# A change to a kernel

A Trainium2 kernel in Tile. Each change is traced through the code before it is run; then its result is given, and at the end why.

## The inputs

From the reference program:

~~~python
D_MODEL = 2048
BATCH = 1
SEQ = 256
DEPTH = 1
CHUNK = 64
SUB_CHUNK = 16
CONV_WIDTH = 4
GDN_HEAD_DIM = 128
GDN_HEADS = D_MODEL // (2 * GDN_HEAD_DIM)
GDN_WIDTH = GDN_HEADS * GDN_HEAD_DIM
HGRN_HEAD_DIM = 128
HGRN_VALUE_DIM = 128
HGRN_HEADS = D_MODEL // (2 * HGRN_VALUE_DIM)
HGRN_WIDTH = HGRN_HEADS * HGRN_HEAD_DIM
HGRN_V_WIDTH = HGRN_HEADS * HGRN_VALUE_DIM
D_MIX = GDN_WIDTH + HGRN_V_WIDTH
IN_PROJ_WIDTH = 4 * GDN_WIDTH + 2 * GDN_HEADS + 2 * HGRN_WIDTH + 2 * HGRN_V_WIDTH
D_FF = 4 * D_MODEL
NORM_EPS = 1e-6
L2_EPS = 1e-6
kernel_name = 'hybrid_gdn_hgrn2_block'
_drawn_inputs = setup_inputs
def setup_inputs(seed: int = 0) -> dict:
    key = jax.random.key(seed)
    ks = jax.random.split(key, 16)
    f32 = jnp.float32
    x = jax.random.normal(ks[0], (BATCH, SEQ, D_MODEL), f32)
    w_in = jax.random.normal(ks[1], (DEPTH, D_MODEL, IN_PROJ_WIDTH), f32) * D_MODEL ** -0.5
    conv_w = jax.random.normal(ks[2], (DEPTH, CONV_WIDTH, 3 * GDN_WIDTH), f32) * CONV_WIDTH ** -0.5
    gdn_a_log = jnp.log(jax.random.uniform(ks[3], (DEPTH, GDN_HEADS), f32, 1.0, 16.0))
    dt = jnp.exp(jax.random.uniform(ks[4], (DEPTH, GDN_HEADS), f32, np.log(1e-3), np.log(1e-1)))
    gdn_dt_bias = dt + jnp.log(-jnp.expm1(-dt))
    gdn_norm_w = 1.0 + 0.02 * jax.random.normal(ks[5], (DEPTH, GDN_HEAD_DIM), f32)
    hgrn_lb_logits = 0.1 * jax.random.normal(ks[6], (DEPTH + 1, HGRN_WIDTH), f32)
    hgrn_norm_w = 1.0 + 0.02 * jax.random.normal(ks[7], (DEPTH, HGRN_VALUE_DIM), f32)
    w_out = jax.random.normal(ks[8], (DEPTH, D_MIX, D_MODEL), f32) * D_MIX ** -0.5
    norm_mix_w = 1.0 + 0.02 * jax.random.normal(ks[9], (DEPTH, D_MODEL), f32)
    norm_ffn_w = 1.0 + 0.02 * jax.random.normal(ks[10], (DEPTH, D_MODEL), f32)
    w_ff1 = jax.random.normal(ks[11], (DEPTH, D_MODEL, D_FF), f32) * D_MODEL ** -0.5
    w_ff2 = jax.random.normal(ks[12], (DEPTH, D_FF, D_MODEL), f32) * D_FF ** -0.5
    norm_final_w = 1.0 + 0.02 * jax.random.normal(ks[13], (D_MODEL,), f32)
    return {'x': x, 'w_in': w_in, 'conv_w': conv_w, 'gdn_a_log': gdn_a_log,
            'gdn_dt_bias': gdn_dt_bias, 'gdn_norm_w': gdn_norm_w, 'hgrn_lb_logits': hgrn_lb_logits,
            'hgrn_norm_w': hgrn_norm_w, 'w_out': w_out, 'norm_mix_w': norm_mix_w,
            'norm_ffn_w': norm_ffn_w, 'w_ff1': w_ff1, 'w_ff2': w_ff2, 'norm_final_w': norm_final_w}
def setup_inputs(seed=0):
    import zlib
    import numpy as np
    out = dict(_drawn_inputs(seed))
    spreads = {}
    factors = {'gdn_norm_w': 20.925,
     'hgrn_lb_logits': 8.0,
     'hgrn_norm_w': 22.84,
     'norm_mix_w': 3.188,
     'norm_ffn_w': 12.027,
     'norm_final_w': 7.697}
    for name, (base, spread) in spreads.items():
        noise = np.random.default_rng([zlib.crc32(name.encode()), seed]).standard_normal(out[name].shape)
        drawn = base * np.exp(spread * noise) if base else spread * noise
        out[name] = jnp.asarray(drawn.astype(out[name].dtype))
    for name, factor in factors.items():
        out[name] = (out[name] * factor).astype(out[name].dtype)
    return out
~~~

## The kernel

This version passes the check below. Parts that the changes do not touch are left out, as marked.

~~~python
from contextlib import ExitStack
import concourse.bass as bass
import concourse.tile as tile
from concourse import mybir
from concourse._compat import with_exitstack
F32 = mybir.dt.float32
F32R = mybir.dt.float32r
AF = mybir.ActivationFunctionType
ALU = mybir.AluOpType
AX = mybir.AxisListType
PSUM = bass.MemoryType.PSUM
DRAM = bass.MemoryType.DRAM
P = 128
T = 256
D = 2048
KT = D // P
DFF = 8192
NH = 8
CH = 64
EPS = 1e-6
NKEEP = 130
LEVELS = (32, 16, 8, 4, 2)
NL = len(LEVELS)
NM = NL + 1
_CONST_COLS = {}
def _constants():
# ... lines 27 to 29 left out
    same = (i // CH) == (j // CH)
# ... lines 31 to 54 left out
    }
    at, cols = 0, []
    for name, v in parts.items():
        _CONST_COLS[name] = (at, at + v.shape[1])
        at += v.shape[1]
        cols.append(np.asarray(v, np.float32))
    return np.ascontiguousarray(np.concatenate(cols, 1))
RB, UB, MXB = 2, 1, 2
SOLVE_AT, INVERT_AT = 9, 7
@with_exitstack
def hybrid_block(ctx: ExitStack, tc: tile.TileContext, x, xt, w_in, w_ab, params, w_out, w_ff1, w_ff2,
                 norm_final_w, consts, out):
    nc = tc.nc
    PE, ACT, DVE, POOL, SP = nc.tensor, nc.scalar, nc.vector, nc.gpsimd, nc.sync
    def view(ap, off, dims):
        return bass.AP(ap.tensor, ap.offset + off, [list(ap.ap[0])] + [list(d) for d in dims])
    nc.scalar.preload_act_table_set("natural_log_exp_and_others")
    cpool = ctx.enter_context(tc.tile_pool(name="cpool", bufs=1))
    wpool = ctx.enter_context(tc.tile_pool(name="wpool", bufs=3))
    spool = ctx.enter_context(tc.tile_pool(name="spool", bufs=3))
    bpool = ctx.enter_context(tc.tile_pool(name="bpool", bufs=1))
    dpool = ctx.enter_context(tc.tile_pool(name="dpool", bufs=1, space=DRAM))
    psA = ctx.enter_context(tc.tile_pool(name="psA", bufs=4, space=PSUM))
    yctx = ExitStack()
    hpool = yctx.enter_context(tc.tile_pool(name="hpool", bufs=1))
    ypool = yctx.enter_context(tc.tile_pool(name="ypool", bufs=1))
    NYA = 12
    yTa = ypool.tile([P, NYA, 2 * T], F32R, tag="yT", name="yTa")
    mctx = ExitStack()
    mp = mctx.enter_context(tc.tile_pool(name="mp", bufs=1))
    psM = mctx.enter_context(tc.tile_pool(name="psM", bufs=MXB, space=PSUM))
    def wtile():
        return wpool.tile([P, 2048], F32, tag="w", name="w")
    def acc_a():
        return psA.tile([P, 512], F32, tag="acc", name="acc")
    def mx(name):
        return psM.tile([P, 512], F32, tag="mx", name=name)
    def sv(name):
        return psM.tile([P, 512], F32, tag="sv", name=name, bufs=4 - MXB)
    def split(w, n, hi=None, lo=None, pieces=1, eng=DVE):
        if hi is None:
            hi = spool.tile([P, n], F32R, tag="hi", name="hi")
            lo = spool.tile([P, n], F32R, tag="lo", name="lo")
        if pieces == 1:
            ACT.copy(hi, w)
            eng.tensor_tensor(out=lo, in0=w, in1=hi.bitcast(F32), op=ALU.subtract)
        else:
            for i in range(pieces):
                s = slice(i * n // pieces, (i + 1) * n // pieces)
                split(w[:, s], None, hi[:, s], lo[:, s], eng=eng)
        return hi, lo
    big = hpool.tile([P, 2 * D], F32, tag="h", name="big")
    x3 = big.rearrange("p (k t) -> p k t", k=KT)
    cst = cpool.tile([P, NKEEP], F32, tag="cst", name="cst")
    cst_a = mp.tile([P, consts.shape[1] - NKEEP], F32, tag="cst", name="cst_a")
    prm = cpool.tile([P, NPARAM], F32, tag="prm", name="prm")
    w_first = [wtile() for _ in range(2)]
    ACT.dma_start(prm, params)
    def load(eng, dst, src, pieces):
        for a, b in pieces:
            eng.append((dst[:, a:b], src[:, a:b]))
# ... lines 116 to 122 left out
    wab = mp.tile([P, KT, 16], F32, tag="Xt", name="wab")
    def C(name):
        a, b = _CONST_COLS[name]
        return cst[:, a:b] if b <= NKEEP else cst_a[:, a - NKEEP:b - NKEEP]
# ... lines 127 to 130 left out
    xT = bpool.tile([P, KT, 2 * T], F32R, tag="xT", name="xT")
    rB = cpool.tile([P, T], F32, tag="rB", name="rB")
    junk = mp.tile([P, 1024], F32, tag="big", name="junk")
    sums = mp.tile([P, 1024], F32, tag="u", name="sums")
    def to_T(dst, k, pt, wcol):
        ACT.activation(dst[:, k, 0:T], pt, AF.Copy, scale=wcol)
        DVE.scalar_tensor_tensor(out=dst[:, k, T:2 * T], in0=pt, scalar=wcol,
                                 in1=dst[:, k, 0:T].bitcast(F32), op0=ALU.mult, op1=ALU.subtract)
# ... lines 139 to 144 left out
    ones_r = cpool.tile([P, P], F32R, tag="ones_r", name="ones_r")
    def squares(c, after):
        t = junk if c else sums
        DVE.tensor_copy(t[:, 0:1], after)
        ACT.activation(t, big[:, c * 1024:(c + 1) * 1024], AF.Square)
        if c:
            DVE.tensor_tensor(out=sums, in0=sums, in1=junk, op=ALU.add)
        if c == 3:
            DVE.tensor_copy(ones_r[:, 0:1], after)
            DVE.tensor_copy(ones_r, ones)
    def row_scales():
        for n in (512, 256):
            DVE.tensor_tensor(out=sums[:, 0:n], in0=sums[:, 0:n], in1=sums[:, n:2 * n], op=ALU.add)
        prb = mx("prb")
        PE.matmul(prb[:, 0:T], lhsT=ones, rhs=sums[:, 0:T], start=True, stop=True)
        ACT.activation(rB, prb[:, 0:T], AF.Ln, bias=eps, scale=1.0 / D)
        ACT.activation(rB, rB, AF.Exp, scale=-0.5)
    par = cpool.tile([P, 6, NH], F32, tag="par", name="par")
    lb, oml = par[:, 0, :], par[:, 1, :]
    gnw = cpool.tile([P, 2], F32, tag="gnw", name="gnw")
    def sigmoid_parts(u, r, n):
        ACT.activation(u, r, AF.Abs)
        ACT.activation(u, u, AF.Exp, scale=-1.0)
        ACT.activation(u, u, AF.Ln, bias=1.0)
    def parameters():
        l0, l1 = cols[:, 34:42], cols[:, 42:50]
        DVE.tensor_tensor(out=par[:, 2, :], in0=l0, in1=l1, op=ALU.max)
        DVE.tensor_tensor(out=par[:, 3, :], in0=l0, in1=par[:, 2, :], op=ALU.subtract)
        DVE.tensor_tensor(out=par[:, 4, :], in0=l1, in1=par[:, 2, :], op=ALU.subtract)
        ACT.activation(par[:, 3:5, :], par[:, 3:5, :], AF.Exp)
        DVE.tensor_tensor(out=par[:, 5, :], in0=par[:, 3, :], in1=par[:, 4, :], op=ALU.add)
        DVE.reciprocal(par[:, 5, :], par[:, 5, :])
        DVE.tensor_tensor(out=lb, in0=par[:, 3, :], in1=par[:, 5, :], op=ALU.mult)
        DVE.tensor_scalar(oml, lb, -1.0, 1.0, ALU.mult, ALU.add)
        DVE.tensor_scalar(gnw[:, 0:1], cols[:, 32:33], float(P) ** -0.5, None, ALU.mult)
        DVE.tensor_copy(gnw[:, 1:2], cols[:, 33:34])
    gate = cpool.tile([P, 2, 16], F32, tag="gate", name="gate")
    nsc = cpool.tile([P, 6, NH], F32, tag="nsc", name="nsc")
    def gates():
        ab = spool.tile([P, KT, 2, 16], F32R, tag="hi", name="ab")
# ... lines 185 to 189 left out
        abt = mp.tile([32, 2 * T], F32, tag="fsq2", name="abt")
# ... lines 191 to 198 left out
        raw = mp.tile([P, 2, 16], F32, tag="raw", name="raw")
        u = mp.tile([P, 2, 16], F32, tag="gu", name="gu")
# ... lines 201 to 205 left out
        ea = mp.tile([P, NH], F32, tag="ea", name="ea")
        ACT.activation(ea, hp[:, 0, :], AF.Exp)
        sp = mp.tile([P, 2, NH], F32, tag="sp", name="sp")
# ... lines 209 to 216 left out
        def red(n, *terms):
            for i, (m, g) in enumerate(terms):
                PE.matmul(pn[:, n * NH:(n + 1) * NH], lhsT=m, rhs=g, start=(i == 0), stop=(i == len(terms) - 1))
# ... lines 220 to 229 left out
        gr = mp.tile([NH, T], F32, tag="fsq1", name="gr")
# ... lines 231 to 233 left out
    def project(base, hd, chunk, dsts):
# ... lines 235 to 268 left out
        for g in range(2):
            lot = mp.tile([P, T], F32, tag="lot", name="lot", bufs=2)
# ... lines 271 to 276 left out
    NRING = 12
    PA0 = big[:, 0:5 * 768].rearrange("p (n a t) -> p n a t", n=5, a=2)
    PA1 = mp.tile([P, 3, 2, 384], F32, tag="PA1", name="PA1")
    def PA(hd):
        return PA0[:, hd] if hd < 5 else PA1[:, hd - 5]
    V = mp.tile([P, NH, 2, P], F32, tag="V", name="V")
    SZ = mp.tile([P, NRING, T], F32, tag="SZ", name="SZ")
    scr_g = dpool.tile([NH, T], F32, tag="scr_g", name="scr_g")
    scr_a = dpool.tile([NH, 2, 4, 32, 32], F32, tag="scr_a", name="scr_a")
    HB = 16
    scr_x = dpool.tile([NH * 8, 2, HB * HB], F32, tag="scr_x", name="scr_x")
    def gdn_project(hd):
        pre = mp.tile([P, 4, T], F32, tag="gx", name="pre").rearrange("p a t -> p (a t)")[:, 0:3 * (T + 3)]
        pre = pre.rearrange("p (a t) -> p a t", a=3)
        R = mp.tile([P, 4, T], F32, tag="R", name="R", bufs=RB)
        POOL.memset(pre[:, :, 0:3], 0.0)
        project(0, hd, 0, (pre[:, 0, 3:], pre[:, 1, 3:]))
        project(0, hd, 1, (pre[:, 2, 3:], R[:, 3, :]))
        return pre, R
    def gdn_mix(hd, pre, R):
        for i in range(3):
            def wc(j):
                n = j * 24 + i * 8 + hd
                return cw[:, n:n + 1]
# ... lines 301 to 304 left out
        u = mp.tile([P, 4, T], F32, tag="u", name="u", bufs=UB)
# ... lines 306 to 315 left out
        shi = mp.tile([P, 2 * T], F32R, tag="Xn", name="shi")
        slo = mp.tile([P, 2 * T], F32R, tag="Yd", name="slo")
# ... lines 318 to 328 left out
        big2 = mp.tile([P, 1024], F32, tag="big", name="dt")
# ... lines 330 to 354 left out
    def yT(k, a, b):
        return yTa[:, k, a:b] if k < NYA else yTb[0][:, k - NYA, a:b]
    def finish_heads(h0, nh, po, sz, scale, bank):
        n = nh * T
        if h0 >= NYA and not yTb:
            yTb[0] = ypool.tile([P, 2 * NH - NYA, 2 * T], F32R, tag="yb", name="yTb")
        sq = mp.tile([P, n], F32, tag=f"fsq{nh}", name="fsq", bufs=1)
        ACT.activation(sq, po, AF.Square)
        pm = bank("pm")[:, 0:n]
        shi = mp.tile([P, n], F32R, tag="Xn" if nh == 2 else "sh", name="shi")
        slo = mp.tile([P, n], F32R, tag="Yd" if nh == 2 else "vv", name="slo")
# ... lines 366 to 375 left out
        hi, lo = src[:, hs:hs + nh, 0:T], src[:, hs:hs + nh, T:]
        split(yv, None, hi, lo)
    NB = 2 * NH
    def gdn_invert():
        X = mp.tile([P, HB, HB], F32, tag="X", name="X")
# ... lines 381 to 383 left out
        tmp = mp.tile([P, 64], F32, tag="Xt", name="Xt")
        POOL.affine_select(out=X, in_=X, compare_op=ALU.is_gt, fill=0.0, base=0, pattern=[[-1, HB], [1, HB]],
                           channel_multiplier=0)
        POOL.memset(view(X[:, 0, 0:1], 0, [[HB + 1, HB]]), 1.0)
        for j in range(HB - 1):
# ... lines 389 to 392 left out
            POOL.tensor_tensor(out=X[:, j + 1:, 0:ncol], in0=X[:, j + 1:, 0:ncol], in1=t3, op=ALU.subtract)
        POOL.affine_select(out=X, in_=X, compare_op=ALU.is_ge, fill=0.0, base=0, pattern=[[1, HB], [-1, HB]],
                           channel_multiplier=0)
        for n in range(2):
            POOL.dma_start(scr_x[:, n], X[64 * n:64 * n + 64].rearrange("p i m -> p (i m)"))
        Xq = mp.tile([P, NB, HB], F32, tag="Xt", name="Xq")
# ... lines 399 to 402 left out
    def gdn_solve(Xq):
        Xn = mp.tile([P, NB, 32], F32, tag="Xn", name="Xn")
        Yd = mp.tile([P, NB, 32], F32, tag="Yd", name="Yd")
# ... lines 406 to 415 left out
        Pm = mp.tile([P, NB, HB], F32, tag="Xt", name="Pm")
# ... lines 417 to 423 left out
        Y = ypool.tile([P, NB, P], F32, tag="yb", name="Y")
        XP = mp.tile([P, NB, 64], F32, tag="X", name="XP")
# ... lines 426 to 432 left out
        def amat(i, rows, c):
            hd, t = divmod(i, 2)
            return PA(hd)[rows, 1, t * T + c.start:t * T + c.stop]
        pP, pX = sv("pP"), sv("pX")
        Pn = Xn
        LH = [(64 * u, 64 * u + 32, slice(64 * u, 64 * u + 32), slice(64 * u + 32, 64 * u + 64)) for u in range(2)]
# ... lines 439 to 456 left out
            hs = slice(8 * half, 8 * half + 8)
            for n in range(8):
                i = 8 * half + n
                PE.matmul(pp[64:128, 64 * n:64 * n + 64], lhsT=amat(i, slice(0, 64), slice(64, 128)), rhs=X6[:, i, :],
                          start=True, stop=True, tile_position=(0, 64))
            ACT.activation(P6[64:128, hs].rearrange("p a m -> p (a m)"), pp[64:128, :], AF.Copy, scale=-1.0)
            for n in range(8):
                i = 8 * half + n
                PE.matmul(pp[0:64, 64 * n:64 * n + 64], lhsT=P6[64:128, i, :], rhs=Y[64:128, i, 64:128],
                          start=True, stop=True, tile_position=(64, 0))
            DVE.tensor_copy(Y[0:64, hs, 64:128], pp[0:64, :].rearrange("p (a m) -> p a m", m=64))
        for q in range(NH // 4):
            hs = slice(4 * q, 4 * q + 4)
            pw = sv("pw0")
            for n in range(4):
                hd = 4 * q + n
                PE.matmul(pw[:, n * P:(n + 1) * P], lhsT=Y[:, 2 * hd, :], rhs=V[:, hd, 0, :], start=True, stop=True)
            ACT.copy(V[:, hs, 0, :], pw.rearrange("p (a e) -> p a e", a=4))
            pr = sv("pr")
            for n in range(4):
                hd = 4 * q + n
                PE.matmul(pr[:, n * P:(n + 1) * P], lhsT=PA(hd)[:, 1, P:T], rhs=V[:, hd, 0, :], start=True, stop=True)
            DVE.tensor_tensor(out=V[:, hs, 1, :], in0=V[:, hs, 1, :], in1=pr.rearrange("p (a e) -> p a e", a=4),
                              op=ALU.subtract)
            pw = sv("pw1")
            for n in range(4):
                hd = 4 * q + n
                PE.matmul(pw[:, n * P:(n + 1) * P], lhsT=Y[:, 2 * hd + 1, :], rhs=V[:, hd, 1, :], start=True, stop=True)
            ACT.copy(V[:, hs, 1, :], pw.rearrange("p (a e) -> p a e", a=4))
        for pair in range(NH // 2):
            po = sv("po")
            for n in range(2):
                hd, c = 2 * pair + n, n * T
                PE.matmul(po[:, c:c + T], lhsT=V[:, hd, 0, :], rhs=PA(hd)[:, 0, 0:T], start=True, stop=False)
                PE.matmul(po[:, c + P:c + T], lhsT=V[:, hd, 1, :], rhs=PA(hd)[:, 0, T:384], start=False, stop=True)
            finish_heads(2 * pair, 2, po, SZ[:, 2 * pair:2 * pair + 2, :].rearrange("p a t -> p (a t)"), 1.0 / P, sv)
    def hgrn_project(hd):
        R = mp.tile([P, 4, T], F32, tag="R", name="R", bufs=RB)
        project(4112, hd, 0, (R[:, 0, :], R[:, 1, :]))
        project(4112, hd, 1, (R[:, 3, :], R[:, 2, :]))
        return R
    def hgrn_mix(hd, R):
        pv = mx("pvh")
        for hf in range(2):
            PE.transpose(pv[:, hf * P:(hf + 1) * P], R[:, 3, hf * P:(hf + 1) * P], ident)
        vv = mp.tile([P, 2, P], F32, tag="vv", name="vv")
        ACT.copy(vv.rearrange("p a e -> p (a e)"), pv[:, 0:T])
        u = mp.tile([P, 4, T], F32, tag="u", name="u", bufs=UB)
        sigmoid_parts(u[:, 0:3, :], R[:, 0:3, :], 3 * T)
        DVE.scalar_tensor_tensor(out=u[:, 3, :], in0=R[:, 1, :], scalar=0.0, in1=u[:, 1, :], op0=ALU.max, op1=ALU.add)
        DVE.scalar_tensor_tensor(out=u[:, 0:3, :], in0=R[:, 0:3, :], scalar=0.0, in1=u[:, 0:3, :],
                                 op0=ALU.min, op1=ALU.subtract)
        ACT.activation(u[:, 0:3, :], u[:, 0:3, :], AF.Exp)
        ACT.activation(u[:, 3, :], u[:, 3, :], AF.Exp, scale=-1.0)
        gx = mp.tile([P, 4, T], F32, tag="gx", name="gx")
        KQ, pb = gx[:, 0:2], gx[:, 2:4]
        DVE.tensor_tensor(out=KQ[:, 1, :], in0=R[:, 0, :], in1=u[:, 0, :], op=ALU.mult)
        DVE.tensor_scalar(KQ[:, 0, :], u[:, 3, :], oml[:, hd:hd + 1], None, ALU.mult)
        DVE.scalar_tensor_tensor(out=SZ[:, (NH + hd) % NRING, :], in0=R[:, 2, :], scalar=gnw[:, 1:2], in1=u[:, 2, :],
                                 op0=ALU.mult, op1=ALU.mult)
        lf = view(u, 0, [[2 * T, 2], [1, T]])
        fg = u[:, 1, :]
        DVE.tensor_scalar(fg, fg, oml[:, hd:hd + 1], lb[:, hd:hd + 1], ALU.mult, ALU.add)
        BIG = 2.0 ** 63
        DVE.tensor_scalar(lf[:, 0, :], fg, 1.0 / BIG, None, ALU.max)
        DVE.tensor_scalar(lf[:, 1, :], fg, BIG, 1.0, ALU.mult, ALU.min)
        ACT.activation(lf, lf, AF.Ln)
        POOL.tensor_tensor(out=lf[:, 0, :], in0=lf[:, 0, :], in1=lf[:, 1, :], op=ALU.add)
        b = pb[:, 1, :]
        DVE.tensor_tensor_scan(b, C("reset"), lf[:, 0, :], 0.0, ALU.mult, ALU.add)
        POOL.tensor_scalar(pb[:, 0, :], b, -1.0, None, ALU.mult)
        E = mp.tile([P, NL + 2, T], F32, tag="big", name="E")
        for n, m in enumerate(LEVELS):
            nb = T // (2 * m)
            DVE.tensor_tensor(out=E[:, n, :].rearrange("p (a s i) -> p a s i", s=2, i=m),
                               in0=view(gx, 2 * T, [[2 * m, nb], [T + m, 2], [1, m]]),
                               in1=view(gx, 3 * T + m - 1, [[2 * m, nb], [-T, 2], [0, m]]), op=ALU.add)
        bend = view(gx, 3 * T + CH - 1, [[CH, 4], [0, CH]])
        POOL.tensor_tensor(out=E[:, NL, :].rearrange("p (a t) -> p a t", t=CH), in0=bend,
                           in1=pb[:, 0, :].rearrange("p (a t) -> p a t", t=CH), op=ALU.add)
        ACT.activation(E[:, 0:NL + 1, :], E[:, 0:NL + 1, :], AF.Exp)
        ACT.activation(E[:, NL + 1, :], b, AF.Exp)
        ec = mp.tile([P, 4], F32, tag="ec", name="ec")
        POOL.memset(ec[:, 1:3], 1.0)
        ACT.activation(ec[:, 0:1], pb[:, 1, 2 * CH - 1:2 * CH], AF.Exp)
        ACT.activation(ec[:, 3:4], pb[:, 1, 3 * CH - 1:3 * CH], AF.Exp)
        for n, m in enumerate(LEVELS):
            nb = T // (2 * m)
            ev = E[:, n, :].rearrange("p (a s i) -> p a s i", s=2, i=m)
            DVE.tensor_tensor(out=ev, in0=ev, in1=view(gx, 0, [[2 * m, nb], [T + m, 2], [1, m]]), op=ALU.mult)
        DVE.tensor_tensor(out=E[:, NL:, :], in0=E[:, NL:, :], in1=KQ, op=ALU.mult)
        DVE.tensor_tensor(out=gx[:, 2], in0=KQ[:, 1], in1=fg, op=ALU.mult)
        L = mp.tile([P, 2, 2, CH], F32, tag="L", name="L")
        DVE.tensor_tensor(out=L, in0=view(E, NL * T, [[T + P, 2], [CH, 2], [1, CH]]),
                          in1=ec.rearrange("p (a c) -> p a c", a=2).unsqueeze(3).to_broadcast([P, 2, 2, CH]),
                          op=ALU.mult)
        pd, pa = mx("pd"), mx("pa")
        for n in range(1, NL + 1):
            for blk in range(8):
                t, q = divmod(blk, 4)
                s = slice(32 * blk, 32 * blk + 32)
                c = t * NM * 32 + (n - 1) * 32
                if n < NL:
                    PE.matmul(pd[32 * q:32 * q + 32, c:c + 32], lhsT=E[:, n, s], rhs=E[:, n, s], start=True, stop=True,
                              tile_position=(0, 32 * q))
                else:
                    PE.matmul(pd[32 * q:32 * q + 32, c:c + 64], lhsT=KQ[:, 0, s],
                              rhs=view(gx, T + 32 * blk, [[T, 2], [1, 32]]),
                              start=True, stop=True, tile_position=(0, 32 * q))
        for c in range(4):
            t, q = divmod(c, 2)
            o0 = t * T + 64 * q + 32
            PE.matmul(pa[64 * q:64 * q + 32, o0:o0 + 32], lhsT=E[:, 0, 64 * c:64 * c + 32],
                      rhs=E[:, 0, 64 * c + 32:64 * c + 64], start=True, stop=True, tile_position=(0, 64 * q))
        for t in range(2):
            o0 = t * T + 64
            PE.matmul(pa[0:64, o0:o0 + 64], lhsT=E[:, NL, t * P:t * P + 64],
                      rhs=E[:, NL + 1, t * P + 64:t * P + 128], start=True, stop=True)
        PE.matmul(pa[:, P:T], lhsT=L[:, 0].rearrange("p a t -> p (a t)"), rhs=L[:, 1].rearrange("p a t -> p (a t)"),
                  start=True, stop=True)
        md = pd[:, 0:2 * NM * 32].rearrange("p (t n c) -> p t n c", t=2, n=NM)
        DVE.tensor_tensor(out=md, in0=md,
                          in1=C("hmask").rearrange("p (n c) -> p n c", n=NM).unsqueeze(1).to_broadcast([P, 2, NM, 32]),
                          op=ALU.mult)
        rd = mp.tile([P, 2, 32], F32, tag="rd", name="rd")
        DVE.tensor_reduce(out=rd, in_=md.rearrange("p t n c -> p t c n"), op=ALU.add, axis=AX.X)
        A = mp.tile([P, 384], F32, tag="A", name="A")
        for t in range(2):
            POOL.tensor_tensor(out=A[:, t * T:t * T + P].rearrange("p (b c) -> p b c", b=4),
                               in0=rd[:, t, :].unsqueeze(1).to_broadcast([P, 4, 32]),
                               in1=C("blk").unsqueeze(2).to_broadcast([P, 4, 32]), op=ALU.mult)
        ACT.copy(A[:, P:T], pa[:, P:T])
        ACT.copy(view(A[0:64], 64, [[T, 2], [1, 64]]), view(pa[0:64], 64, [[T, 2], [1, 64]]))
        for q in range(2):
            r = slice(64 * q, 64 * q + 32)
            ACT.copy(view(A[r], 64 * q + 32, [[T, 2], [1, 32]]), view(pa[r], 64 * q + 32, [[T, 2], [1, 32]]))
        po = mx("poh")[:, 0:T]
        PE.matmul(po, lhsT=vv[:, 0, :], rhs=A[:, 0:T], start=True, stop=False)
        PE.matmul(po[:, P:], lhsT=vv[:, 1, :], rhs=A[:, T:384], start=False, stop=True)
        finish_heads(NH + hd, 1, po, SZ[:, (NH + hd) % NRING, :], 1.0, mx)
    st = gdn_project(0)
    parameters()
    gates()
    for n in range(2 * NH):
        if n + 1 < 2 * NH:
            nx = gdn_project(n + 1) if n + 1 < NH else hgrn_project(n + 1 - NH)
        if n == SOLVE_AT:
            gdn_solve(Xn)
        if n < NH:
            gdn_mix(n, *st)
        else:
            hgrn_mix(n - NH, st)
        if n == INVERT_AT:
            Xn = gdn_invert()
        st = nx
    mctx.close()
    psB = ctx.enter_context(tc.tile_pool(name="psB", bufs=4, space=PSUM))
    def acc_b():
        return psB.tile([P, 512], F32, tag="accb", name="accb")
    wp2 = ctx.enter_context(tc.tile_pool(name="wp2", bufs=2, side="right"))
    tq = ctx.enter_context(tc.tile_pool(name="tq", bufs=1, side="right"))
    t1 = ExitStack()
    tp = t1.enter_context(tc.tile_pool(name="tp", bufs=1, side="right"))
    pairs = [0]
    def split_pair(w):
        n = pairs[0] = pairs[0] + 1
        pool, t = (spool, "") if n % 5 < 3 else (wp2, "2")
        return split(w, None, *[pool.tile([P, 1024], F32R, tag=p + t, name=p + t) for p in ("hi", "lo")])
    KP = KT // 2
    SUMS = (2, 4, 6)
    sets = bpool.tile([P, 8192], F32R, tag="xT", name="sets")
    sets2 = tp.tile([P, 2 * 1792], F32R, tag="s2", name="sets2")
    plain = [kp for kp in range(KP) if kp not in SUMS]
    def a_plain(kp):
        n = plain.index(kp)
        return sets[:, n * 1024:(n + 1) * 1024].rearrange("p (k s) -> p k s", k=2)
    def a_sums(kp):
        t, at = (sets, 6144) if kp == SUMS[0] else (sets2, (SUMS.index(kp) - 1) * 1792)
        return t[:, at:at + 1792].rearrange("p (s n t) -> p s n t", s=2, n=7)
    h = hpool.tile([P, 2 * D], F32, tag="h", name="h").rearrange("p (f c) -> p f c", f=2)
    scr_h = dpool.tile([2, P, D], F32, tag="scr_h", name="scr_h")
    for hf in range(2):
        SP.dma_start(h[:, hf, :], x[hf * P:(hf + 1) * P, :])
    octx = ExitStack()
    op = octx.enter_context(tc.tile_pool(name="op", bufs=1))
    sqj = op.tile([P, 1024], F32, tag="sqj", name="sqj")
    fs = cpool.tile([P, 16], F32, tag="fs", name="fs")
    fills = []
    def fill(n=1):
        for _ in range(n):
            if fills:
                fills.pop(0)()
    def blocks(kp, acc):
        pt = acc()
        for kk in range(2):
            for hf in range(2):
                c = (2 * kp + kk) * P
                PE.transpose(pt[:, kk * T + hf * P:kk * T + hf * P + P], h[:, hf, c:c + P], ident)
        wc = [cols[:, 16 + 2 * kp + kk:17 + 2 * kp + kk] for kk in range(2)]
        if kp in plain:
            for kk in range(2):
                to_T(a_plain(kp), kk, pt[:, kk * T:(kk + 1) * T], wc[kk])
            return
        X = op.tile([P, 8, P], F32, tag="X", name="X", bufs=2)
        ACT.activation(view(X, P, [[-P, 2], [1, P]]), pt[:, 0:T].rearrange("p (a t) -> p a t", a=2), AF.Copy, scale=wc[0])
        ACT.activation(X[:, 2:4, :].rearrange("p a t -> p (a t)"), pt[:, T:2 * T], AF.Copy, scale=wc[1])
        DVE.tensor_tensor(out=X[:, 4], in0=X[:, 0], in1=X[:, 3], op=ALU.add)
        DVE.tensor_tensor(out=X[:, 5], in0=X[:, 4], in1=X[:, 1], op=ALU.subtract)
        DVE.tensor_tensor(out=X[:, 6], in0=X[:, 1], in1=X[:, 0], op=ALU.subtract)
        DVE.tensor_tensor(out=X[:, 7], in0=X[:, 2], in1=X[:, 5], op=ALU.subtract)
        st = a_sums(kp)
        split(X[:, 1:8], None, st[:, 0], st[:, 1])
    for nh in range(2):
        acc = (acc_a, acc_b)[nh]
        accs = [acc() for _ in range(4)]
        for kp in range(8):
            w = wtile()
            SP.dma_start(w, w_out[nh * 8 + kp])
            for kk in range(2):
                k = 2 * kp + kk
                wk = w[:, kk * 1024:(kk + 1) * 1024]
                hi, lo = split(wk, 1024) if nh == 0 else split_pair(wk)
                for hf in range(2):
                    for a, ww in ((0, hi), (T, hi), (0, lo)):
                        st = yT(k, a + hf * P, a + hf * P + P)
                        for c in range(2):
                            PE.matmul(accs[2 * hf + c], lhsT=st, rhs=ww[:, c * 512:(c + 1) * 512],
                                      start=(k == 0 and a == 0 and ww is hi), stop=(k == 2 * NH - 1 and ww is lo))
        for hf in range(2):
            for c in range(2):
                hv = h[:, hf, nh * 1024 + c * 512:nh * 1024 + (c + 1) * 512]
                DVE.tensor_tensor(out=hv, in0=accs[2 * hf + c], in1=hv, op=ALU.add)
            hv = h[:, hf, nh * 1024:(nh + 1) * 1024]
            ACT.activation(sqj, hv, AF.Square, accum_out=fs[:, 2 * hf + nh:2 * hf + nh + 1])
            SP.dma_start(scr_h[hf, :, nh * 1024:(nh + 1) * 1024], hv)
        for kp in range(nh * 4, nh * 4 + 4):
            if nh == 0:
                blocks(kp, acc)
            else:
                fills.append(lambda kp=kp: blocks(kp, acc_b))
    NF = DFF // P
    NG = NF // 2
    NGR = 8
    gt = []
    def g(kp):
        return gt[kp // (NG // 2)][:, kp % (NG // 2)]
    AT = ((1, 0), (2, 3))
    def product(dst, a, b, start, stop):
        (ah, al), (bh, bl) = a, b
        PE.matmul(dst, lhsT=ah, rhs=bh, start=start, stop=False)
        PE.matmul(dst, lhsT=al, rhs=bh, start=False, stop=False)
        PE.matmul(dst, lhsT=ah, rhs=bl, start=False, stop=stop)
    def halves(hl):
        return [[t[:, c * 512:(c + 1) * 512] for t in hl] for c in range(2)]
    def turn(ng, n, src, acc):
        half, hf = n // 2, n % 2
        pt = acc()
        for c in range(4):
            PE.transpose(pt[:, c * P:(c + 1) * P], src[:, c * P:(c + 1) * P], ident)
        kp = 4 * ng + 2 * half
        ACT.activation(view(g(kp), (0 if hf else P), [[4 * P, 2], [3 * P if hf else P, 2], [1, P]]),
                       pt.rearrange("p (a k t) -> p a k t", a=2, k=2), AF.Square)
    def plain_quad(E, A, B, first, last, n_fill=0, last3=False):
        def one(n, kk):
            hf, c = divmod(n, 2)
            product(E[n], A(kk, hf), B[kk][c], first and kk == 0, (last or last3 and n == 3) and kk == 1)
        for n, kk in [(n, kk) for n in range(4) for kk in range(2)] if last else \
                [(n, kk) for kk in range(2) for n in range(4)]:
            one(n, kk)
            if (n, kk) == (3, 0):
                fill(n_fill)
    def plain_weights(w):
        B12, B11 = halves(split_pair(w[:, 0:1024]))
        B21, B22 = halves(split_pair(w[:, 1024:2048]))
        return (B11, B12), (B21, B22)
    def sum_quad(E, M, A, w, a0, z0):
        TT = tq.tile([P, 2048], F32, tag="TT", name="TT")
        B = [w[:, c * 512:(c + 1) * 512] for c in range(4)]
        T1, T2, T4 = [TT[:, c * 512:(c + 1) * 512] for c in (0, 2, 3)]
        B21, B22 = halves(split_pair(w[:, 1024:2048]))
        DVE.tensor_tensor(out=TT[:, 0:1024].rearrange("p (a c) -> p a c", a=2), in0=view(w, 0, [[1536, 2], [1, 512]]),
                          in1=view(w, 512, [[-512, 2], [1, 512]]), op=ALU.subtract)
        B1, B3 = halves(split_pair(TT[:, 0:1024]))
        DVE.tensor_tensor(out=T2, in0=B[3], in1=T1, op=ALU.subtract)
        DVE.tensor_tensor(out=T4, in0=B[2], in1=T2, op=ALU.subtract)
        B2, B4 = halves(split_pair(TT[:, 1024:2048]))
        B11 = [tq.tile([P, 512], F32R, tag=t, name=t) for t in ("hi4", "lo4")]
        split(B[1], None, *B11)
        p1, p5, p6, p7 = M
        for dst, a, b in ((E[0], 1, B21), (E[1], 6, B22), (p5, 3, B1), (p7, 5, B3), (p6, 4, B2), (E[2], 2, B4),
                          (p1, 0, B11)):
            m = a in (0, 3, 4, 5)
            product(dst, A[a], b, a0 and m, z0 and m)
    def joins(M):
        p1, p5, p6, p7 = M
        C4 = cp.tile([P, 4, 512], F32, tag="C", name="C4")
        ACT.copy(C4[:, 0], p1)
        DVE.tensor_tensor(out=C4[:, 1], in0=p6, in1=C4[:, 0], op=ALU.add)
        DVE.tensor_tensor(out=C4[:, 2], in0=p5, in1=C4[:, 1], op=ALU.add)
        DVE.tensor_tensor(out=C4[:, 3], in0=p7, in1=C4[:, 2], op=ALU.add)
        DVE.tensor_tensor(out=C4[:, 1], in0=p7, in1=C4[:, 1], op=ALU.add)
        return C4
    c1 = ExitStack()
    for ng in range(NGR):
        bank_e, bank_m = (acc_a, acc_b) if ng % 2 == 0 else (acc_b, acc_a)
        E = [bank_e() for _ in range(4)]
        M = None
        for kp in range(KP):
            w = wtile()
            SP.dma_start(w, w_ff1[ng * KP + kp])
            if kp not in SUMS:
                st = a_plain(kp)
                plain_quad(E, lambda kk, hf: [st[:, kk, c + hf * P:c + hf * P + P] for c in (0, T)], plain_weights(w),
                           kp == 0, kp == KP - 1, 0 if kp == 0 else 2)
                if kp == 0:
                    fill(2)
                if ng == 0 and kp == 1:
                    for hf in range(2):
                        DVE.tensor_tensor(out=fs[:, 4 + hf:5 + hf], in0=fs[:, 2 * hf:2 * hf + 1],
                                          in1=fs[:, 2 * hf + 1:2 * hf + 2], op=ALU.add)
                    DVE.tensor_scalar(fs[:, 4:6], fs[:, 4:6], 1.0 / D, EPS, ALU.mult, ALU.add)
                    DVE.reciprocal(fs[:, 6:8], fs[:, 4:6])
                    octx.close()
                    yctx.close()
                    fp = ctx.enter_context(tc.tile_pool(name="fp", bufs=1))
                    gt += [fp.tile([P, NG // 2, 4 * P], F32, tag=f"g{i}", name=f"g{i}") for i in range(2)]
                    cp = c1.enter_context(tc.tile_pool(name="cp", bufs=1))
                continue
            if M is None:
                M = [bank_m() for _ in range(4)]
            st = a_sums(kp)
            sum_quad(E, M, [(st[:, 0, n, :], st[:, 1, n, :]) for n in range(7)], w, kp == SUMS[0], kp == SUMS[-1])
            if kp == SUMS[-1]:
                C4 = joins(M)
        for at, p in ((0, E[0]), (2, E[1]), (1, E[2]), (3, E[3])):
            DVE.tensor_tensor(out=C4[:, at], in0=p, in1=C4[:, at], op=ALU.add)
            ACT.activation(C4[:, at], C4[:, at], AF.Relu)
            fills.append(lambda ng=ng, at=at, src=C4[:, at], acc=bank_e: turn(ng, at, src, acc))
    t1.close()
    f2 = ctx.enter_context(tc.tile_pool(name="f2", bufs=1, side="right"))
    tail = bpool.tile([P, 8192], F32, tag="xT", name="tail")
    h, nfw, o0 = tail[:, 0:2 * D].rearrange("p (f c) -> p f c", f=2), tail[:, 2 * D:3 * D], tail[:, 3 * D:]
    for hf in range(2):
        SP.dma_start(h[:, hf, :], scr_h[hf])
    SP.dma_start(nfw, norm_final_w.unsqueeze(0).to_broadcast([P, D]))
    fin = cpool.tile([P, 12], F32, tag="fin", name="fin")
    sqf = f2.tile([P, 512], F32, tag="sqf", name="sqf")
    o = [o0, None]
    NP = 5
    DVE.memset(fin, 0.0)
    def weighted(hf, a, b):
        DVE.scalar_tensor_tensor(out=o[hf][:, a:b], in0=h[:, hf, a:b], scalar=float(D) ** 0.5, in1=nfw[:, a:b],
                                 op0=ALU.mult, op1=ALU.mult)
    def piece(hf, n, a, b, acc, with_o=True):
        hv = h[:, hf, a:b]
        DVE.scalar_tensor_tensor(out=hv, in0=acc, scalar=fs[:, 6 + hf:7 + hf], in1=hv, op0=ALU.mult, op1=ALU.add)
        ACT.activation(sqf[:, 0:b - a], hv, AF.Square, accum_out=fin[:, hf * NP + n:hf * NP + n + 1])
        if with_o:
            weighted(hf, a, b)
    def row_rstd(hf, n, last):
        s = fin[:, 2 * NP + hf:2 * NP + hf + 1]
        DVE.tensor_reduce(out=s, in_=fin[:, hf * NP:hf * NP + n], op=ALU.add, axis=AX.X)
        DVE.tensor_scalar(s, s, D * EPS, None, ALU.add)
        def go():
            r = fin[:, hf * NP + last:hf * NP + last + 1]
            DVE.tensor_tensor(out=r, in0=r, in1=s, op=ALU.add)
            POOL.tensor_tensor(out=r, in0=r, in1=C("nhalf"), op=ALU.pow)
            return r
        return go
    def scaled(hf, eng, a, b, s):
        if eng is ACT:
            ACT.activation(h[:, hf, a:b], o[hf][:, a:b], AF.Copy, scale=s)
        else:
            DVE.tensor_scalar(h[:, hf, a:b], o[hf][:, a:b], s, None, ALU.mult)
        (ACT if eng is ACT else SP).dma_start(out[0, hf * P:(hf + 1) * P, a:b], h[:, hf, a:b])
    SUMS2 = (3, 7, 10, 14, 17, 21, 24, 28)
    TAIL = 2
    KP2 = NF // 2
    def a2_plain(kp):
        gs = f2.tile([P, 2, 4, P], F32R, tag="gs", name="gs", bufs=3)
        split(g(kp).rearrange("p (n t) -> p n t", n=4), None, gs[:, 0], gs[:, 1])
        return lambda kk, hf: (gs[:, 0, AT[kk][hf]], gs[:, 1, AT[kk][hf]])
    def a2_sums(kp):
        X, S = g(kp).rearrange("p (n t) -> p n t", n=4), f2.tile([P, 4, P], F32, tag="S", name="S")
        DVE.tensor_tensor(out=S[:, 0], in0=X[:, 0], in1=X[:, 3], op=ALU.add)
        DVE.tensor_tensor(out=S[:, 1], in0=S[:, 0], in1=X[:, 1], op=ALU.subtract)
        DVE.tensor_tensor(out=S[:, 2], in0=X[:, 1], in1=X[:, 0], op=ALU.subtract)
        DVE.tensor_tensor(out=S[:, 3], in0=X[:, 2], in1=S[:, 1], op=ALU.subtract)
        st = f2.tile([P, 2, 7, P], F32R, tag="st", name="st")
        split(X[:, 1:4], None, st[:, 0, 0:3], st[:, 1, 0:3])
        split(S, None, st[:, 0, 3:7], st[:, 1, 3:7])
        return [(st[:, 0, n], st[:, 1, n]) for n in range(7)]
    def add_to_h(hf, a, part):
        hv = h[:, hf, a:a + 512]
        DVE.scalar_tensor_tensor(out=hv, in0=part, scalar=fs[:, 6 + hf:7 + hf], in1=hv, op0=ALU.mult, op1=ALU.add)
    for q in range(2):
        bank_e, bank_m = bank_m, bank_e
        E = [bank_e() for _ in range(4)]
        M = None
        held = []
        for kp in range(KP2):
            w = wtile()
            SP.dma_start(w, w_ff2[q * KP2 + kp])
            if kp in SUMS2:
                if M is None:
                    M = [bank_m() for _ in range(4)]
                sum_quad(E, M, a2_sums(kp), w, kp == SUMS2[0], kp == SUMS2[-1])
                if kp == SUMS2[-1]:
                    C4 = joins(M)
                    for n in range(4):
                        add_to_h(n % 2, q * 1024 + n // 2 * 512, C4[:, n])
                    if q == 1:
                        c1.close()
                        o[1] = ctx.enter_context(tc.tile_pool(name="op2", bufs=1)).tile([P, D], F32, tag="o1", name="o1")
                        weighted(1, 0, 1024)
                continue
            A, B = a2_plain(kp), plain_weights(w)
            if kp >= KP2 - TAIL:
                held.append((kp, A, B))
                continue
            plain_quad(E, A, B, kp == 0, False, 2 if kp == 1 else 0, q == 1 and kp == KP2 - TAIL - 1)
            if kp == 0:
                fill(2)
        def finish(n, c0=0, cols=512, bank=None):
            hf, c = divmod(n, 2)
            for kp, A, B in held:
                for kk in range(2):
                    bh, bl = B[kk][c]
                    if bank is None:
                        product(E[n], A(kk, hf), (bh, bl), False, kp == KP2 - 1 and kk == 1)
                    else:
                        product(bank, A(kk, hf), (bh[:, c0:c0 + cols], bl[:, c0:c0 + cols]),
                                kp == KP2 - TAIL and kk == 0, kp == KP2 - 1 and kk == 1)
        if q == 0:
            for n in range(4):
                finish(n)
                if n < 2:
                    piece(0, n, n * 512, n * 512 + 512, E[n])
                else:
                    piece(1, n - 2, (n - 2) * 512, (n - 2) * 512 + 512, E[n], False)
    add_to_h(1, 1536, E[3])
    for c in (2, 3):
        finish(c - 2)
        piece(0, c, c * 512, (c + 1) * 512, E[c - 2])
    s = row_rstd(0, 3, 3)()
    for c in range(4):
        scaled(0, ACT if c == 1 else DVE, c * 512, (c + 1) * 512, s)
    finish(2)
    piece(1, 2, 1024, 1536, E[2])
    for n in range(2):
        bank = bank_m()[:, 0:256]
        finish(3, n * 256, 256, bank)
        piece(1, 3 + n, 1536 + n * 256, 1792 + n * 256, bank)
        if n == 0:
            rstd_1 = row_rstd(1, 4, 4)
    s = rstd_1()
    for eng, a, b in ((ACT, 0, 512), (DVE, 768, 1408), (ACT, 512, 768), (DVE, 1408, 2048)):
        scaled(1, eng, a, b, s)
NPARAM = 162
def _laid_out(i):
    import numpy as np
    w = i["w_in"][0]
    groups = []
    for base in (0, 4112):
        v = w[:, base:base + 4096].reshape(2, 8, P, 2, 2, NH, P)
        groups.append(v.transpose(5, 3, 0, 2, 1, 4, 6).reshape(4 * NH, P, 2048))
    f1 = i["w_ff1"][0].reshape(8, 2, P, 8, 2, 512)
    f2 = i["w_ff2"][0].reshape(32, 2, P, 2, 2, 512)
    def columns(a):
        return a.reshape(-1, P).T
    params = [columns(i[n]) for n in ("norm_mix_w", "norm_ffn_w", "gdn_norm_w", "hgrn_norm_w", "hgrn_lb_logits", "conv_w")]
    params += [np.broadcast_to(i[n], (P, NH)) for n in ("gdn_a_log", "gdn_dt_bias")]
    return {
        "x": i["x"][0],
        "xt": i["x"][0].T.reshape(KT, P, T).transpose(1, 0, 2),
        "w_in": np.concatenate(groups),
        "w_ab": w[:, 4096:4112].reshape(KT, P, 16).transpose(1, 0, 2),
        "params": np.concatenate(params, 1),
        "w_out": i["w_out"][0].reshape(8, 2, P, 2, 1024).transpose(3, 0, 2, 1, 4).reshape(16, P, 2048),
        "w_ff1": np.concatenate([f1[:, kk, :, :, nb] for kk, nb in ((0, 1), (0, 0), (1, 0), (1, 1))], 3).transpose(2, 0, 1, 3)
        .reshape(64, P, 2048),
        "w_ff2": np.concatenate([f2[:, kk, :, :, nb] for kk, nb in ((0, 1), (0, 0), (1, 0), (1, 1))], 3).transpose(2, 0, 1, 3)
        .reshape(64, P, 2048),
        "norm_final_w": i["norm_final_w"],
        "consts": _constants(),
    }
def kernel(**inputs):
    import numpy as _np
    import concourse.bacc as _bacc
    import concourse.tile as _tile
    from concourse import mybir as _mybir
    from concourse.bass_utils import run_bass_kernel_spmd as _run
    nc = _bacc.Bacc("TRN2", target_bir_lowering=False, num_devices=1)
    arrays, args = {}, []
    for name, a in _laid_out({n: _np.asarray(v) for n, v in inputs.items()}).items():
        a = _np.ascontiguousarray(a)
        arrays[f"in_{name}_dram"] = a
        args.append(nc.dram_tensor(f"in_{name}_dram", a.shape, _mybir.dt.from_np(a.dtype), kind="ExternalInput").ap())
    args.append(nc.dram_tensor("out_0_dram", (1, T, D), F32, kind="ExternalOutput").ap())
    with _tile.TileContext(nc, schedule_with_timeline_sim=True) as tc:
        hybrid_block(tc, *args)
    r = _run(nc, [arrays], core_ids=[0])
    return r.results[0]["out_0_dram"]
~~~

## The check

Each version is built for the chip and then run in the instruction-level simulator with its race detector on. The run must end, and the outputs must be finite and agree with the reference within bounds. A version can fail by a data race, a semaphore race, a deadlock, NaN or inf, wrong values, a read of memory that it has not written, or a refusal by the build. The simulator fills memory that was never written with NaN and refuses most reads of bytes that still belong to an earlier tile. Tile gives a tile its slot at its first write; tiles of one tag take their slots in the order in which the code first writes them, while other ready work may be reordered; a deadlock over slots is found when the kernel is built.

## Change 1, to the kernel above

~~~diff
--- before.py
+++ after.py
@@ -623,15 +623,17 @@
         pool, t = (spool, "") if n % 5 < 3 else (wp2, "2")
         return split(w, None, *[pool.tile([P, 1024], F32R, tag=p + t, name=p + t) for p in ("hi", "lo")])
     KP = KT // 2
-    SUMS = (2, 4, 6)
+    SUMS = ((2, 4, 6), (1, 2, 4, 6))
+    WITH_SUMS = (2, 1, 4, 6)
     sets = bpool.tile([P, 8192], F32R, tag="xT", name="sets")
-    sets2 = tp.tile([P, 2 * 1792], F32R, tag="s2", name="sets2")
-    plain = [kp for kp in range(KP) if kp not in SUMS]
+    sets2 = tp.tile([P, 3 * 1792], F32R, tag="s2", name="sets2")
+    plain = [kp for kp in range(KP) if kp not in SUMS[0]]
     def a_plain(kp):
         n = plain.index(kp)
         return sets[:, n * 1024:(n + 1) * 1024].rearrange("p (k s) -> p k s", k=2)
     def a_sums(kp):
-        t, at = (sets, 6144) if kp == SUMS[0] else (sets2, (SUMS.index(kp) - 1) * 1792)
+        n = WITH_SUMS.index(kp)
+        t, at = (sets2, (n - 1) * 1792) if n else (sets, 6144)
         return t[:, at:at + 1792].rearrange("p (s n t) -> p s n t", s=2, n=7)
     h = hpool.tile([P, 2 * D], F32, tag="h", name="h").rearrange("p (f c) -> p f c", f=2)
     scr_h = dpool.tile([2, P, D], F32, tag="scr_h", name="scr_h")
@@ -656,6 +658,7 @@
         if kp in plain:
             for kk in range(2):
                 to_T(a_plain(kp), kk, pt[:, kk * T:(kk + 1) * T], wc[kk])
+        if kp not in WITH_SUMS:
             return
         X = op.tile([P, 8, P], F32, tag="X", name="X", bufs=2)
         ACT.activation(view(X, P, [[-P, 2], [1, P]]), pt[:, 0:T].rearrange("p (a t) -> p a t", a=2), AF.Copy, scale=wc[0])
@@ -761,10 +764,11 @@
         bank_e, bank_m = (acc_a, acc_b) if ng % 2 == 0 else (acc_b, acc_a)
         E = [bank_e() for _ in range(4)]
         M = None
+        with_sums = SUMS[ng % 2]
         for kp in range(KP):
             w = wtile()
             SP.dma_start(w, w_ff1[ng * KP + kp])
-            if kp not in SUMS:
+            if kp not in with_sums:
                 st = a_plain(kp)
                 plain_quad(E, lambda kk, hf: [st[:, kk, c + hf * P:c + hf * P + P] for c in (0, T)], plain_weights(w),
                            kp == 0, kp == KP - 1, 0 if kp == 0 else 2)
@@ -785,8 +789,9 @@
             if M is None:
                 M = [bank_m() for _ in range(4)]
             st = a_sums(kp)
-            sum_quad(E, M, [(st[:, 0, n, :], st[:, 1, n, :]) for n in range(7)], w, kp == SUMS[0], kp == SUMS[-1])
-            if kp == SUMS[-1]:
+            sum_quad(E, M, [(st[:, 0, n, :], st[:, 1, n, :]) for n in range(7)], w, kp == with_sums[0],
+                     kp == with_sums[-1])
+            if kp == with_sums[-1]:
                 C4 = joins(M)
         for at, p in ((0, E[0]), (2, E[1]), (1, E[2]), (3, E[3])):
             DVE.tensor_tensor(out=C4[:, at], in0=p, in1=C4[:, at], op=ALU.add)
~~~

### Trace

1. The diff, hunk by hunk.
 - `SUMS` becomes a pair of tuples, one per parity of `ng`, and `WITH_SUMS = (2, 1, 4, 6)` is added.
 - `sets2` in `tp` grows from 2 * 1792 to 3 * 1792 columns; `plain` is computed from `SUMS[0]`.
 - `a_sums` indexes through `WITH_SUMS`.
 - `blocks`: the `return` moves out of the plain branch to `if kp not in WITH_SUMS`, so kp 1 writes both its plain set and its sums set. This touches tag `X` in `op` and one transpose bank.
 - ff1 loop: `with_sums = SUMS[ng % 2]`. In odd groups kp 1 goes through `sum_quad` instead of `plain_quad`, which touches the moments of `M`'s allocation and of `fill`.
 - The start and stop arguments and the `joins` condition use `with_sums`.

2. Indices. `plain` stays [0, 1, 3, 5, 7], giving five sets of 1024 in `sets`, columns 0 to 5119. kp 2 has n = 0 and lies at 6144 to 7935 of 8192. kp 1, 4, 6 have n = 1, 2, 3 and lie in `sets2` at 0, 1792, 3584, ending at 5376 = 3 * 1792. No overlap and no overrun.

3. Does kp 1's sums set get written before it is read? `for kp in range(nh * 4, nh * 4 + 4)` with `nh == 0` calls `blocks(1, acc)` directly. The plain branch writes `a_plain(1)`, then the code falls on to `X`. `view(X, P, [[-P, 2], [1, P]])` writes X[1] and X[0], the next activation writes X[2:4], and the four DVE operations write X[4..7]. `split(X[:, 1:8], None, st[:, 0], st[:, 1])` then writes all 2 * 7 * 128 columns. The first read is in ng 1. `pt` gains two readers inside the same tile, and these are tracked. This is sound.

4. Space. `sets2` goes from 14336 to 21504 bytes per partition.
 - The tightest moment for it is after `fp` and `cp` open, beside `cpool`, `wpool`, `spool`, `bpool`, `wp2` and `tq`.
 - After `t1.close()` the same neighbours stand beside `f2`: gs 3 * 4096 = 12288, S 2048, st 7168, sqf 2048, together 23552 bytes. The passing version holds that while `cp` is still open.
 - 21504 is below 23552, so this moment fits.
 - Before that, `hpool` 16 KiB + `ypool` 32 KiB + `op` 12 KiB = 60 KiB stand where `fp` 64 KiB + `cp` 8 KiB come later, so that moment is smaller still.

 No refusal for space.

5. Accumulation flags in an odd group. E is started at kp 0 by `kp == 0` in `plain_quad`; `sum_quad` adds to E[0], E[1], E[2] with `m` false, so start and stop are both false. M is started at `kp == with_sums[0]` = 1 and stopped at 6; E is stopped at kp 7. One start per bank, as the Trainium skill's PSUM page asks: the first matmul of a group clears the written bits of its bank. The flags are right.

6. The pool closing under `if ng == 0 and kp == 1` sits inside the plain branch. For ng 0 `with_sums` is (2, 4, 6), so kp 1 is plain and the branch is reached; `fp`, `gt` and `cp` exist before the first `joins` at kp 6. Closed.

7. The fills. Each trip through the plain branch pops fills: kp 0 passes `n_fill` 0 and then runs `fill(2)`; the others pass 2.
 - ng 0: four block fills are waiting. kp 0 pops two and kp 1 pops two, all on `acc_b`. M is taken at kp 2, also from `acc_b`, after the fills. As before.
 - End of ng 0: four lambdas `turn(ng, at, src, acc)` are appended with `acc=bank_e`, which is `acc_a`, and `src=C4[:, at]`.
 - ng 1: `bank_e` = `acc_b`, `bank_m` = `acc_a`. kp 0 pops two turns (at 0 and 2), each taking one `acc_a` tile.
 - ng 1, kp 1: it is in `with_sums`, so no fill runs. `M = [bank_m() for _ in range(4)]` takes four `acc_a` tiles, and `sum_quad` writes all of p1, p5, p6, p7 in that trip.
 - kp 2: sums, no fill.
 - kp 3: plain, `n_fill` 2: the turns for at 1 and 3 run here, each with `pt = acc()` from `acc_a`.

 Before the change both remaining turns ran at kp 1, ahead of M.

8. Can the late `pt` get a bank? `psA` has `bufs=4` under the single tag `acc`. In written order after ng 0's E come pt, pt, M[0..3], then pt (at 1). The four M tiles occupy all four slots from kp 1 onward. They are read only in `joins(M)`, at kp 6: `ACT.copy(C4[:, 0], p1)`, then p6, p5, p7. So pt for at 1 needs at least M[0] to be released, which needs `ACT.copy(C4[:, 0], p1)` to have run.

9. Can the transposes simply be put off until after `joins`? The scheduler may let other ready work go ahead, so kp 4 and kp 6 matmuls can pass the blocked transposes. The question is what `joins` itself needs. `C4 = cp.tile([P, 4, 512], F32, tag="C", name="C4")` comes from `cp`, opened with `bufs=1`. Its first write is exactly `ACT.copy(C4[:, 0], p1)`, and the only slot belongs to ng 0's C4. That tile is released only after all its accessors, which include `PE.transpose(pt[:, c * P:(c + 1) * P], src[:, c * P:(c + 1) * P], ident)` for at 1 and 3, with `src` a slice of the old C4.

10. The cycle therefore closes.
 - The transposes of at 1 (ng 0) wait for an `acc` slot in `psA`.
 - All four slots are held by M of ng 1, whose release waits for `joins`.
 - The first instruction of `joins` waits for the `C` slot.
 - That slot is held by ng 0's C4, whose release waits for the transposes of at 1 and 3.

 Could any other slot serve? `psB` is a different pool, and the lambda's `acc` is fixed to `acc_a`. Could the transposes go before M? Tiles of one tag are first written in code order, and pt comes after M's kp 1 writes. Neither escape exists, whatever the order of other work.

11. Remaining places. kp 1's weights in odd groups go through `sum_quad`, with the layout that kp 2, 4, 6 use; `_laid_out` arranges all ff1 tiles alike. In ff2 `SUMS2` is untouched. `KP` and `g(kp)` are unaffected. No wrong value shows there.

12. Weighing. Indices, space, flags and the writer of the new sums all hold. The one fault is the two turns left over when M is taken at kp 1 in ng 1: four PSUM slots and a single `C` slot wait on each other on every schedule. The forecast is that the build finds a slot deadlock in the second ff1 group before any simulation.

Verdict before the run: it deadlocks (chance of passing: 3 in 100).

### Result

The version deadlocked.

~~~text
DeadlockException: Deadlock detected!
Tile tail_8613 (needed by I-8616, InstDMACopy from kernel.py::806) is waiting for a slot of tag 'xT' of pool 'bpool' (bufs=1); all of that tag's slots are held by sets_5147.
Tile acc_6320 (needed by I-6321, InstMatmult from kernel.py::718) is waiting for a slot of tag 'acc' (without tag= or offset=, a tile's tag is its name) of pool 'psA' (bufs=4); all of that tag's slots are held by acc_6210, acc_6211, acc_6212, acc_6213.
Tile C4_6464 (needed by I-6465, InstTensorCopy from kernel.py::756) is waiting for a slot of tag 'C' of pool 'cp' (bufs=1); all of that tag's slots are held by C4_6110.
Tile hi_6620 (needed by I-6622, InstTensorCopy from kernel.py::99) is waiting for a slot of tag 'hi' (without tag= or offset=, a tile's tag is its name) of pool 'spool' (bufs=3); all of that tag's slots are held by hi_6518, hi_6522, hi_6615.
Tile hi2_6657 (needed by I-6659, InstTensorCopy from kernel.py::99) is waiting for a slot of tag 'hi2' (without tag= or offset=, a tile's tag is its name) of pool 'wp2' (bufs=2); all of that tag's slots are held by hi2_6564, hi2_6568.
Tile w_6766 (needed by I-6767, InstDMACopy from kernel.py::770) is waiting for a slot of tag 'w' (without tag= or offset=, a tile's tag is its name) of pool 'wpool' (bufs=3); all of that tag's slots are held by w_6655, w_6689, w_6732.
Tile hi4_6707 (needed by I-6709, InstTensorCopy from kernel.py::99) is waiting for a slot of tag 'hi4' (without tag= or offset=, a tile's tag is its name) of pool 'tq' (bufs=1); all of that tag's slots are held by hi4_6630.
Tile TT_6691 (needed by I-6696, InstTensorTensor from kernel.py::740) is waiting for a slot of tag 'TT' (without tag= or offset=, a tile's tag is its name) of pool 'tq' (bufs=1); all of that tag's slots are held by TT_6614.
If the tiles on a line above must be live at the same time, raise bufs= for their tag or give some of them another tag.
[cut]
~~~

## Trying a fix

Steps 7 to 10 found it: acc_6320 is the late turn's `pt`; acc_6210 to acc_6213 are M, whose `joins` needs C4_6464 while that turn still reads C4_6110. The repair runs the two left-over turns before M's first write.

~~~diff
--- before.py
+++ after.py
@@ -788,4 +788,5 @@
                 continue
             if M is None:
+                fill(2)
                 M = [bank_m() for _ in range(4)]
             st = a_sums(kp)
~~~

In odd groups all four turns now write their `acc` tiles before M, so the old C4 can be released before `joins`. In even groups kp 0 and kp 1 have emptied `fills`, so the call does nothing. Space is unchanged. One more `split_pair` per odd group shifts the rotation, but any five consecutive pairs still take three `spool` and two `wp2` slots, and four are held at most. Rounding from the extra sums remains the main risk. Chance of passing: 90 in 100.

The patched version passed the check.

The run confirms that the slot cycle is gone and that the outputs agree with the reference; the patched version was not run on a chip. The patch cures the fault for the check and keeps every sum set. It gives up only the later place of two turns: in odd groups they are issued together ahead of kp 1's products. A larger `fill` after kp 0 would also put them ahead of `M`.

## Why change 1 failed

The rule that decides the case is stated with the check: a tile gets its slot at its first write, and tiles of one tag are first written in code order. So a deferred `pt` coded after `M` cannot go ahead of it, whatever else the scheduler reorders. Before the change, kp 1 was plain in every group and popped the last two turns before `M` was first written.

On a chip. The build stops while the instructions are being ordered, so no program exists and nothing reaches a chip.

On a chip. The build stops while the instructions are being ordered, so no program exists and nothing reaches a chip.

The trace in hindsight. Steps 7 to 10 decided it, and they hold: they count the turns left after ng 1's kp 0 and follow both slot waits to the point where they meet.

Recounted and right: `sets2` at 5376 columns or 21504 bytes, `f2` at 23552 bytes, 60 KiB against 72 KiB, and the fill order 0, 2, 1, 3. The patched version passes with the same sums layout, which supports the clearance of indices, space and flags in steps 2 to 5. No step rested on left-out lines.

To carry over. When a change turns a loop trip that also drains deferred work into one that does not, count the deferred items still queued when the next tiles of their tag are taken, and check whether freeing those tiles needs a slot that the deferred items still hold.
